# A change to a kernel

A Trainium2 kernel in raw Bass. Each change is traced through the code before it is run; then its result is given, and at the end why.

## The inputs

From the reference program:

~~~python
D_MODEL = 1024
BATCH = 1
SEQ = 512
DEPTH = 2
DEC_BATCH = 8
DEC_SEQ = 16
PAST_LEN = 512
CHUNK = 64
WINDOW = 128
N_WIN_CHUNKS = WINDOW // CHUNK
HEAD_DIM = 64
HEADS_A = 8
KV_HEADS_A = 2
GROUP = HEADS_A // KV_HEADS_A
SWA_SCALE = HEAD_DIM ** -0.5
HEADS_B = 8
Q_LORA = 384
KV_LORA = 128
NOPE_DIM = 64
ROPE_DIM = 32
V_DIM = 64
MLA_SCALE = (NOPE_DIM + ROPE_DIM) ** -0.5
ROPE_THETA = 10000.0
Q_BLOCK = 128
IN_SPLITS = (HEADS_A * HEAD_DIM, KV_HEADS_A * HEAD_DIM, KV_HEADS_A * HEAD_DIM, Q_LORA, KV_LORA, ROPE_DIM)
IN_W = sum(IN_SPLITS)
NUM_BUCKETS = 32
MAX_DIST = 128
D_FF = 2816
CONV_W = 3
ALPHA = (2 * DEPTH) ** 0.25
BETA = (8 * DEPTH) ** -0.25
LN_EPS = 1e-5
RMS_EPS = 1e-6
kernel_name = 'hybrid_swa_mla_convglu_stream_step'
f32 = jnp.float32
_drawn_inputs = setup_inputs
def setup_inputs(seed: int = 0) -> dict:
    key = jax.random.key(seed)
    ks = iter(jax.random.split(key, 32))
    def nrm(shape, scale):
        return jax.random.normal(next(ks), shape, f32) * scale
    L = DEPTH
    return {
        'x_prompt': nrm((BATCH, SEQ, D_MODEL), 1.0),
        'x_sample': nrm((DEC_BATCH, DEC_SEQ, D_MODEL), 1.0),
        'cache_swa_k': nrm((L, DEC_BATCH, WINDOW, KV_HEADS_A, HEAD_DIM), 1.0),
        'cache_swa_v': nrm((L, DEC_BATCH, WINDOW, KV_HEADS_A, HEAD_DIM), 1.0),
        'cache_mla_ckv': nrm((L, DEC_BATCH, PAST_LEN, KV_LORA), 1.0),
        'cache_mla_krope': nrm((L, DEC_BATCH, PAST_LEN, ROPE_DIM), 1.0),
        'state_conv': nrm((L, DEC_BATCH, CONV_W - 1, D_FF), 1.0),
        'rel_bias': nrm((NUM_BUCKETS, HEADS_A), 0.5),
        'w_in': nrm((L, D_MODEL, IN_W), D_MODEL ** -0.5),
        'attn_sinks': nrm((L, HEADS_A), 1.0),
        'q_norm': 1.0 + nrm((L, Q_LORA), 0.02),
        'w_uq': nrm((L, Q_LORA, HEADS_B, NOPE_DIM + ROPE_DIM), Q_LORA ** -0.5),
        'kv_norm': 1.0 + nrm((L, KV_LORA), 0.02),
        'w_uk': nrm((L, KV_LORA, HEADS_B, NOPE_DIM), KV_LORA ** -0.5),
        'w_uv': nrm((L, KV_LORA, HEADS_B, V_DIM), KV_LORA ** -0.5),
        'w_proj_a': nrm((L, HEADS_A * HEAD_DIM, D_MODEL), (HEADS_A * HEAD_DIM) ** -0.5),
        'w_proj_b': nrm((L, HEADS_B * V_DIM, D_MODEL), (HEADS_B * V_DIM) ** -0.5),
        'w_gate': nrm((L, D_MODEL, 2 * D_MODEL), D_MODEL ** -0.5),
        'b_gate': nrm((L, 2 * D_MODEL), 0.02),
        'w_out': nrm((L, D_MODEL, D_MODEL), D_MODEL ** -0.5 * BETA),
        'ln1_g': 1.0 + nrm((L, D_MODEL), 0.02),
        'ln1_b': nrm((L, D_MODEL), 0.02),
        'w_up': nrm((L, D_MODEL, 2 * D_FF), D_MODEL ** -0.5),
        'conv_w': nrm((L, CONV_W, D_FF), CONV_W ** -0.5),
        'conv_b': nrm((L, D_FF), 0.02),
        'w_down': nrm((L, D_FF, D_MODEL), D_FF ** -0.5 * BETA),
        'ln2_g': 1.0 + nrm((L, D_MODEL), 0.02),
        'ln2_b': nrm((L, D_MODEL), 0.02),
    }
def setup_inputs(seed=0):
    import zlib
    import numpy as np
    out = dict(_drawn_inputs(seed))
    spreads = {}
    factors = {'cache_mla_ckv': 2.826,
     'cache_mla_krope': 5.388,
     'rel_bias': 3.221,
     'attn_sinks': 8.0,
     'q_norm': 8.0,
     'kv_norm': 2.977,
     'b_gate': 8.0,
     'conv_b': 8.0}
    for name, (base, spread) in spreads.items():
        noise = np.random.default_rng([zlib.crc32(name.encode()), seed]).standard_normal(out[name].shape)
        drawn = base * np.exp(spread * noise) if base else spread * noise
        out[name] = __import__('jax').numpy.asarray(drawn.astype(out[name].dtype))
    for name, factor in factors.items():
        out[name] = (out[name] * factor).astype(out[name].dtype)
    return out
~~~

## The kernel

This version passes the check below. Parts that the changes do not touch are left out, as marked.

~~~python
from contextlib import ExitStack
import numpy as np
import concourse.bass as bass
from concourse import mybir
F32 = mybir.dt.float32
F32R = mybir.dt.float32r
ALU = mybir.AluOpType
ACT = mybir.ActivationFunctionType
AX = mybir.AxisListType.X
P = 128
DEPTH, D, SEQ, NREQ, TDEC, PAST, CHUNK, WINDOW = 2, 1024, 512, 8, 16, 512, 64, 128
TS = NREQ * TDEC
T = SEQ + TS
HT = T // 2
KD = D // P
HEADS, GROUPS, HD = 8, 2, 64
GH = HEADS // GROUPS
QL, KVL, ROPE, NOPE, VD = 384, 128, 32, 64, 64
KQ = QL // P
# ... lines 20 to 23 left out
ALPHA = (2 * DEPTH) ** 0.25
# ... lines 25 to 39 left out
S_GATE = S_UQ + len(UQ_W)
S_PROJ = S_GATE + KD
S_OUT = S_PROJ + 4
# ... lines 43 to 46 left out
assert NS == S_DN2 + KD and NS % 2 == 0
H_GP = S_GATE
NS_HOST = NS + 4
# ... lines 50 to 57 stand in the diff
J_UP2 = J_DN1 + KD
# ... lines 59 to 64 stand in the diff
USERS = ([(0, 1), (2, 3), (4, 4), (5, 6), (9, 10), (J_KA, J_VA), (J_NOPE + 3,) * 2, (J_ROPE[1],) * 2]
         + [None] * KD + [(J_PROJ + 4 * k + 1, J_PROJ + 4 * k + 3) for k in range(4)]
         + [(before_norm(J_OUT, 2 * k), before_norm(J_OUT, 2 * k + 1)) for k in range(4)]
         + [(J_UP1 + 2 * k, J_UP1 + 2 * k + 1) for k in range(F1)] + [(J_DN1 + k,) * 2 for k in range(KD)]
         + [(J_UP2 + 2 * k, J_UP2 + 2 * k + 1) for k in range(F2)] + [(before_norm(J_DN2, k),) * 2 for k in range(KD)])
# ... lines 70 to 80 left out
UNITS = [("Ap", i, g) for i in range(NB) for g in range(GH // 2)] + [("As", r, 0) for r in range(NREQ)]
# ... lines 82 to 84 left out
    UNITS.append(("Bs", _r, 0))
NU = len(UNITS)
NAP = sum(x[0] == "Ap" for x in UNITS)
# ... lines 88 to 93 stand in the diff
    return 2 + 3 * (u // 4) + min(u % 4, 3)
def gate_behind(u):
    return range(gates_before(u), gates_before(u + 1))
# ... lines 97 to 99 left out
def build(nc, inp, out):
    ctx = ExitStack()
    with ctx:
        def sb(name, shape, dt=F32):
            return ctx.enter_context(nc.sbuf_tensor(name, shape, dt))
        x_hi = sb("x_hi", [P, KD, T], F32R)
        x_lo = sb("x_lo", [P, KD, T], F32R)
# ... lines 107 to 128 left out
        def place(name, at, shape, dt=F32):
            size = int(np.prod(shape[1:]))
            used[0] = max(used[0], at + size)
            with ExitStack() as s:
                if at:
                    s.enter_context(nc.sbuf_tensor("below_" + name, [P, at], F32))
                return s.enter_context(nc.sbuf_tensor(name, shape, dt))
        y_a = place("y_a", 0, [P, GH, T])
# ... lines 137 to 139 left out
        y_b = place("y_b", 4 * T, [P, 4, T])
# ... lines 141 to 187 left out
        o += NB * HEADS * VD
        third_z = [place("third_z%d" % k, o - NB * HEADS * VD + 1024 * k, [P, 1024], F32R) for k in range(2)]
# ... lines 190 to 206 stand in the diff
        std = place("std", 36 * T, [P, T])
        sq = place("sq", 37 * T, [P, 2, T])
# ... lines 209 to 219 left out
        ctx.enter_context(nc.sbuf_tensor("arena", [P, used[0]], F32))
        ps = ctx.enter_context(nc.psum_tensor("ps", [P, 8, 512], F32))
        def sem(name):
            return ctx.enter_context(nc.semaphore(name))
        raw_loaded = [sem("raw_loaded0"), sem("raw_loaded1")]
        raw_free, whi_ready, wlo_ready = sem("raw_free"), sem("whi_ready"), sem("wlo_ready")
        low_made = sem("low_made")
        job_done, job_taken = sem("job_done"), sem("job_taken")
        table_loaded, consts_loaded = sem("table_loaded"), sem("consts_loaded")
        x_loaded = [sem("x_loaded%d" % k) for k in range(4)]
        first_raw = [sem("first_raw%d" % k) for k in range(2)]
        table_once = sem("table_once")
        table_done, table_stored, bias_loaded = sem("table_done"), sem("table_stored"), sem("bias_loaded")
        bias_tab, bias_masked = sem("bias_tab"), sem("bias_masked")
        par_loaded = sem("par_loaded")
        sinks_ready = sem("sinks_ready")
        sq_added = sem("sq_added")
        sq_ready, rms_std, cq_scaled, cq_hi_ready, cq_lo_ready = (
            sem("sq_ready"), sem("rms_std"), sem("cq_scaled"), sem("cq_hi_ready"), sem("cq_lo_ready"))
        ckv_ready, kr_ready = sem("ckv_ready"), sem("kr_ready")
        rotating, qr_ready, exp_table = sem("rotating"), sem("qr_ready"), sem("exp_table")
        bs_loaded = sem("bs_loaded")
        mask_made, rows_loaded = sem("mask_made"), sem("rows_loaded")
        rotated_stored, rotated_loaded = sem("rotated_stored"), sem("rotated_loaded")
        kn_even, kn_odd, v_b_ready = sem("kn_even"), sem("kn_odd"), sem("v_b_ready")
        scores_done, peak_ready, exp_ready, probs_ready = (
            sem("scores_done"), sem("peak_ready"), sem("exp_ready"), sem("probs_ready"))
# ... lines 247 to 253 stand in the diff
        gate_loaded = [sem("gate_loaded%d" % k) for k in range(3)]
        res_ready, first_ready, shift_ready, shifted, sq_made = (
            sem("res_ready"), sem("first_ready"), sem("shift_ready"), sem("shifted"), sem("sq_made"))
        added_d, added_sq, first_half_done = sem("added_d"), sem("added_sq"), sem("first_half_done")
        def by_half(name):
            return [sem(name + "0"), sem(name + "1")]
# ... lines 260 to 264 left out
        ext_ready, conv_ready, gelu_ready, fh_ready, fh_hi_ready, fh_lo_ready = (
            sem("ext_ready"), sem("conv_ready"), sem("gelu_ready"), sem("fh_ready"), sem("fh_hi_ready"),
            sem("fh_lo_ready"))
        ext_clear = sem("ext_clear")
        stored, kv_stored, layer_done = sem("stored"), sem("kv_stored"), sem("layer_done")
        settled = sem("settled")
        y_ready, y_stored = sem("y_ready"), sem("y_stored")
        dve_chain = sem("dve_chain")
# ... lines 273 to 282 left out
        def cols(a):
            return slice(a * HT, (a + 1) * HT)
        def halves(ap):
            return ap.rearrange("p (a n) -> p a n", a=2)
        def pair(n, parts=slice(0, P)):
            k = 2 * (n % 4)
            return ps[parts, k:k + 2, 0:HT]
# ... lines 290 to 293 left out
        def settle(eng):
            eng.sem_inc(settled, 1)
        def turned_copy(u, half):
            kind, i, g = UNITS[u]
            b, bank = u % 2, 4 + half
            if kind == "Ap":
                nk = 1 if i == 0 else 2
                to = probs_t[:, b, :].rearrange("p (k g t q) -> p g t k q", k=2, g=GROUPS, t=2)[:, half, :, 0:nk, :]
# ... lines 302 to 305 left out
            if kind == "Bp":
                nk = i + 1
                to = probs_t[:, b, :].rearrange("p (k h q) -> p k h q", k=4, h=2)[:, 0:nk, half, :]
# ... lines 309 to 315 left out
        def rotary_places(x, half):
            to = x[:, half * QL:(half + 1) * QL].rearrange("p (t k h n) -> p t k h n", t=KQ, k=2, h=4)
            return [to[:, :, k] for k in range(2)]
        def row(t, j):
            if isinstance(j, int):
                return t[:, j, :]
            return t[:, bass.ds(j, 1), :].rearrange("p a n -> p (a n)")
# ... lines 323 to 328 left out
        def _(sp):
# ... lines 330 to 347 left out
            for layer in range(DEPTH):
# ... lines 349 to 476 left out
                def load_cache(r):
                    sp.wait_ge(scores_done, layer * NU + (AS_LAST if r == 0 else BS_UNIT[r - 1]) + 1)
                    settle(sp)
                    if r >= 1:
                        sp.wait_ge(out_done, layer * NU + (AS_LAST if r == 1 else BS_UNIT[r - 2]) + 1)
                        settle(sp)
                    row = lambda name: inp[name][bass.ds(layer * NREQ + r, 1)].rearrange("a p n -> p (a n)")
                    sp.dma_start(ckvc[:, r % 2, :], row("ckvc")).then_inc(bs_loaded, 16)
                    sp.dma_start(ckvc_t[:], row("ckvc_t")).then_inc(bs_loaded, 16)
                    sp.dma_start(krc_t[ROPE:2 * ROPE, :], row("krc_t")).then_inc(bs_loaded, 16)
# ... lines 487 to 505 left out
                sp.wait_ge(out_taken, layer * NU + NU)
# ... lines 507 to 526 left out
                sp.wait_ge(ext_ready, layer * NF + NF)
                settle(sp)
                sp.dma_start(out["tail"][bass.ds(layer, 1)].rearrange("a p f n -> p (a f) n"), tail[:]).then_inc(stored, 16)
# ... lines 530 to 536 stand in the diff
        @block.gpsimd
        def _(pool):
            pool.sem_inc(raw_free, 2)
            def taken_over(slab, layer, made):
                pool.wait_ge(low_made, made)
                pool.wait_ge(whi_ready, layer * (2 * NS) + slab * 2 + 2)
                pool.sem_inc(wlo_ready, 2)
                pool.sem_inc(raw_free, 1)
            def low(s, slab, layer=0, made=0, other=1, slot=None, at=None):
                slot = s % 2 if slot is None else slot
                for half in range(2):
                    c = half_slab(s, half)
                    if half == other and made:
                        if half == 1:
                            pool.wait_ge(wlo_ready, layer * (2 * NS) + slab * 2 + 1)
                        pool.wait_ge(low_made, made)
                        pool.sem_inc(wlo_ready, 1)
                        continue
                    pool.wait_ge(whi_ready, layer * (2 * NS) + slab * 2 + (half + 1))
                    hi, to = (w_hi[:, slot, c], w_lo[:, slot, c]) if at is None else (at[0][:, c], at[1][half][:])
                    pool.tensor_tensor(to, w_raw[:, s % 2, c], hi.bitcast(F32), ALU.subtract).then_inc(wlo_ready, 1)
                pool.wait_ge(wlo_ready, layer * (2 * NS) + slab * 2 + 2)
                pool.sem_inc(raw_free, 1)
            low(0, 0, made=1, other=0)
            low(1, 1)
            taken_over(2, 0, low_count(-1, 0))
            for layer in range(DEPTH):
# ... lines 564 to 567 left out
                def low_rotary(s):
                    for half in range(2):
                        pool.wait_ge(whi_ready, layer * (2 * NS) + s * 2 + (half + 1))
                        for to, src, hi in zip(rotary_places(w_lo[:, s % 2, :], half), rotary_parts(w_raw[:, s % 2, :], half),
                                               rotary_places(w_hi[:, s % 2, :], half)):
                            ins = pool.tensor_tensor(to, src, hi.bitcast(F32), ALU.subtract)
                        ins.then_inc(wlo_ready, 1)
                    pool.wait_ge(wlo_ready, layer * (2 * NS) + s * 2 + 2)
                    pool.sem_inc(raw_free, 1)
# ... lines 577 to 593 left out
        def _(act):
# ... lines 595 to 618 left out
            for layer in range(DEPTH):
                def high(s, i=0, per=0, jper=0, halves_=(0, 1)):
                    slab = s + i * per
# ... lines 622 to 636 left out
                def job(n):
                    act.wait_ge(job_done, layer * NJ + JC + n + 1)
# ... lines 639 to 649 left out
                for k, (n, width) in enumerate(((J_SCQ, QL), (J_SCKV, KVL))):
                    job(n)
                    A(halves(rms[:, k, :]), pair(n), ACT.Sqrt, bias=RMS_EPS, scale=1.0 / width).then_inc(rms_std, 1)
                high(5)
                for k in range(KQ):
                    act.wait_ge(cq_scaled, layer * KQ + k + 1)
                    A(cq_hi[:, k, :], cqz[:, k, :], ACT.Copy).then_inc(cq_hi_ready, 1)
                high(6)
                for k in range(4):
                    job(J_KN + k)
                    A(kb[0:NOPE, 2 * k, :], ps[0:NOPE, 2 * ((J_KN + k) % 4), :], ACT.Copy).then_inc(kn_even, 1)
                for k in range(NB):
                    job(J_V + k)
                    A(v_b[:, k, :], ps[:, 2 * ((J_V + k) % 4), :], ACT.Copy).then_inc(v_b_ready, 1)
# ... lines 664 to 668 left out
                def exps(u):
                    kind, i, g = UNITS[u]
                    b = u % 2
                    act.wait_ge(peak_ready, layer * NU + u + 1)
                    if u >= 2:
                        act.wait_ge(turned, layer * NU + u - 1)
# ... lines 675 to 684 left out
                    elif kind == "Bp":
                        n = (i + 1) * P
                        for k in range(2):
                            ins = A(probs[:, b, k * 512:k * 512 + n], ps[:, 2 * b + k, 0:n], ACT.Exp,
# ... lines 689 to 693 left out
                def turned_half(u):
                    act.wait_ge(turned, layer * NU + u + 1)
                    if u >= 2:
                        act.wait_ge(out_done, layer * NU + u - 1)
                    if u < NAP:
                        A(*turned_copy(u, 1), ACT.Copy)
                    A(*turned_copy(u, 0), ACT.Copy).then_inc(turned_act, 1)
                def take_gate(g):
# ... lines 702 to 704 left out
                    act.wait_ge(gate_done, layer * NG + g + 1)
                    A(logits[:, g % 2, :], ps[:, 7, 0:HT], ACT.Identity,
# ... lines 707 to 712 stand in the diff
                exps(1)
                take_gate(1)
                for u in range(NU):
                    turned_half(u)
                    if u + 2 < NU:
# ... lines 718 to 730 stand in the diff
                    for k in range(2):
                        A(gates[:, j % 3, k, :], gates[:, j % 3, k, :], ACT.Sigmoid).then_inc(gates_ready, 1)
                sigmoids(0)
                sigmoids(1)
                for j in range(KD):
# ... lines 736 to 738 left out
                    A(h_hi[:, j, :], mix_a[:], ACT.Copy).then_inc(h_hi_ready, 1)
                    high(S_PROJ + 2 + j // 2, halves_=(j % 2,))
                def shift(job0):
# ... lines 742 to 753 stand in the diff
                    A(sq[:, k % 2, cols(a)], res[:, k, cols(a)], ACT.Square).then_inc(sq_made_h[a], 1)
                def moments(which, job0, a):
# ... lines 756 to 759 left out
                    else:
                        act.wait_ge(job_done, layer * NJ + JC + job0 + J_SUM + 1)
                    act.wait_ge(added_sq_h[a], base * 2 + 2 if a == 0 else base + 1)
                    A(sq[:, 0, cols(a)], one(job0 + J_SUM, a), ACT.Square, scale=1.0 / D).then_inc(mean_sq[a], 1)
                    A(mean[:, cols(a)], one(job0 + J_SUM, a), ACT.Copy, scale=-1.0 / D).then_inc(mean_ready[a], 1)
                def root(which, a):
# ... lines 766 to 771 stand in the diff
                        A(x_hi[:, k, cols(a)], res[:, k, cols(a)], ACT.Identity, bias=vec[:, v_beta + k:v_beta + k + 1]
                          ).then_inc(xn_hi[a], 1)
                    def output(a, k):
                        act.wait_ge(ln_scaled[a], base * KD + k + 1)
                        A(res[:, k, cols(a)], res[:, k, cols(a)], ACT.Identity, bias=vec[:, v_beta + k:v_beta + k + 1]
# ... lines 777 to 790 left out
                    if third is not None:
                        to, s = third
                        third_high(to, s, layer * (NS * 8) + 8 * (s - s % 2) + 16)
# ... lines 794 to 807 left out
                def feed(j, k, jj, job0, n_first, ahead):
                    act.wait_ge(job_done, layer * NJ + JC + n_first + 2 * jj + 1)
# ... lines 810 to 826 left out
                    A(row(hf_hi, jj), f_h[:], ACT.Copy).then_inc(fh_hi_ready, 1)
# ... lines 828 to 869 left out
        def _(dve):
            chained = [0]
            def link(ins):
                chained[0] += 1
                ins.then_inc(dve_chain, 1)
                dve.wait_ge(dve_chain, chained[0])
# ... lines 876 to 878 left out
            TT, TSC, STT = dve.tensor_tensor, dve.tensor_scalar, dve.scalar_tensor_tensor
# ... lines 880 to 902 left out
            for layer in range(DEPTH):
                restart()
                def job(n):
                    dve.wait_ge(job_done, layer * NJ + JC + n + 1)
                def take(n, to, src=None):
                    job(n)
                    dve.tensor_copy(to, pair(n) if src is None else src).then_inc(job_taken, 1)
# ... lines 910 to 1001 left out
                def peaks(u):
                    kind, i, g = UNITS[u]
                    b = u % 2
                    dve.wait_ge(scores_done, layer * NU + u + 1)
                    if kind == "Ap":
# ... lines 1007 to 1014 left out
                        TT(two(st_d[:, b, :]), two(st_nm[:, b, :]), heads(sink_p[:]), ALU.add).then_inc(peak_ready, 1)
                    elif kind == "As":
# ... lines 1017 to 1020 left out
                        TT(st_d[:, b, 0:1], st_nm[:, b, 0:1], sink_s[:], ALU.add).then_inc(peak_ready, 1)
                    else:
# ... lines 1023 to 1028 left out
                        TSC(st_nm[:, b, 0:m], st_mx[:, b, 0:m], -MLA_SCALE, None, ALU.mult).then_inc(peak_ready, 1)
                def normalise(u):
                    kind, i, g = UNITS[u]
                    b = u % 2
                    dve.wait_ge(exp_ready, layer * NU + u + 1)
                    m = {"Ap": GH, "Bp": 2}.get(kind, 1)
                    if kind[0] == "A":
                        link(TT(st_sum[:, b, 0:m], st_sum[:, b, 0:m], st_es[:, b, 0:m], ALU.add))
                    link(dve.reciprocal(st_ri[:, b, 0:m], st_sum[:, b, 0:m]))
                    n = {"Ap": P if i == 0 else WB, "As": SKEYS, "Bp": (i + 1) * P, "Bs": BKEYS}[kind]
                    for t in range(m):
                        pr = probs[:, b, t * (1024 // m):t * (1024 // m) + n]
                        ins = TSC(pr, pr, st_ri[:, b, t:t + 1], None, ALU.mult)
                    ins.then_inc(probs_ready, 1)
                def turned_half(u):
                    dve.wait_ge(turned, layer * NU + u + 1)
                    if u >= 2:
                        dve.wait_ge(out_done, layer * NU + u - 1)
                    dve.tensor_copy(*turned_copy(u, 1)).then_inc(turned_dve, 1)
                def take_out(u):
                    kind, i, g = UNITS[u]
                    o = ps[:, 6, :]
                    dve.wait_ge(out_done, layer * NU + u + 1)
                    if kind == "Ap":
                        to, src = y_a[:, 2 * g:2 * g + 2, i * P:(i + 1) * P], o[:, 0:2 * P].rearrange("p (t q) -> p t q", t=2)
                    elif kind == "As":
                        s0 = SEQ + i * TDEC
                        dve.tensor_copy(y_a[0:HD, :, s0:s0 + TDEC], o[0:HD, 0:HD].rearrange("p (t q) -> p t q", t=GH))
                        to, src = y_a[HD:P, :, s0:s0 + TDEC], o[HD:P, HD:P].rearrange("p (t q) -> p t q", t=GH)
                    elif kind == "Bp":
                        to, src = y_b[:, g, i * P:(i + 1) * P], o[:, 0:P]
# ... lines 1060 to 1065 stand in the diff
                peaks(1)
                normalise(0)
                for u in range(NU):
                    if u + 2 < NU:
# ... lines 1070 to 1072 left out
                    if u + 1 < NU:
                        normalise(u + 1)
                    if u == 1:
                        dve.wait_ge(rotated_stored, (layer + 1) * 64)
# ... lines 1077 to 1096 stand in the diff
                    TT(h_lo[:, j, :], mix_a[:], h_hi[:, j, :].bitcast(F32), ALU.subtract).then_inc(h_lo_ready, 1)
# ... lines 1098 to 1109 stand in the diff
                    dve.sem_inc(job_taken, 1)
# ... lines 1111 to 1121 stand in the diff
                    else:
                        dve.wait_ge(added_d, base * (KF - 1) + k - 1)
                    TT(sum_d[:], res[:, 0, :] if k == 1 else sum_d[:], res[:, k, :], ALU.add).then_inc(added_d, 1)
                def add_sq(which, k):
                    base = layer * 2 + which
                    dve.wait_ge(sq_made, base * KF + k + 1)
                    if k > 1:
# ... lines 1129 to 1134 stand in the diff
                    TT(sum_d[:, cols(a)], sum_d[:, cols(a)], res[:, KF, cols(a)], ALU.add).then_inc(added_d_h[a], 1)
                def add_sq_half(which, a):
                    base = layer * 2 + which
                    dve.wait_ge(added_sq, base * (KF - 1) + KF - 1)
# ... lines 1139 to 1145 stand in the diff
                    dve.wait_ge(sq_made_h[0], base * 2 + 2)
# ... lines 1147 to 1152 stand in the diff
                    else:
                        job(n)
                    TT(res[:, k, cols(a)], one(n, a), res[:, k, cols(a)], ALU.add).then_inc(shifted_h[a], 1)
                    if a == 1:
# ... lines 1157 to 1162 stand in the diff
                        if a == 0:
                            dve.wait_ge(first_half_done, base * 4 + 4)
                        else:
                            job(job0 + J_SQUARES)
                        STT(std[:, cols(a)], one(job0 + J_SQUARES, a), 1.0 / D, sq[:, 0, cols(a)], ALU.mult, ALU.subtract
                            ).then_inc(var_ready[a], 1)
                        dve.wait_ge(mean_ready[a], base + 1)
                        if a == 1:
                            dve.sem_inc(job_taken, 1)
                            dve.wait_ge(var_ready[1], base + 1)
                            dve.sem_inc(job_taken, 1)
                        centre(a, 0)
                        centre(a, 1)
                    def inverse(a):
                        dve.wait_ge(ln_std[a], base + 1)
                        link(dve.reciprocal(std[:, cols(a)], std[:, cols(a)]))
                    def centre(a, k):
                        TT(res[:, k, cols(a)], res[:, k, cols(a)], mean[:, cols(a)], ALU.add).then_inc(centred[a], 1)
                    def tile(a, k):
                        dve.wait_ge(centred[a], base * KD + k + 1)
                        STT(res[:, k, cols(a)], res[:, k, cols(a)], vec[:, v_gain + k:v_gain + k + 1], std[:, cols(a)],
                            ALU.mult, ALU.mult).then_inc(ln_scaled[a], 1)
                        if k + 2 < KD:
                            centre(a, k + 2)
                    def low(a, k):
                        dve.wait_ge(xn_hi[a], base * KD + (KD + k + 1))
                        STT(x_lo[:, k, cols(a)], res[:, k, cols(a)], vec[:, v_beta + k:v_beta + k + 1],
                            x_hi[:, k, cols(a)].bitcast(F32), ALU.add, ALU.subtract).then_inc(xn_lo[a], 1)
# ... lines 1191 to 1222 left out
                        for k in range(KD):
                            low(1, k)
                        third_low(third, second + 1, layer * (2 * NS) + 2 * second + 3)
# ... lines 1226 to 1243 stand in the diff
                    for k in range(2, KF):
                        before(k + 1)
                        if k == KF - 1:
                            before(KF + 1)
                        last_sum(which, before_norm(job0, k), k)
                        add_d(which, k)
                        add_sq(which, k - 1)
                middle(0, J_OUT, before_0)
# ... lines 1252 to 1254 left out
                def feed(j, jj, job0, n_first):
                    w = lambda c: vec[:, bass.ds(V_CW + c * NF + j, 1)]
                    dve.wait_ge(ext_ready, layer * NF + j + 1)
                    dve.sem_inc(job_taken, 1)
                    link(TSC(f_conv[:, 0:NC_], f_ext[:, 2:EXT], w(2), vec[:, bass.ds(V_CB + j, 1)], ALU.mult, ALU.add))
                    link(STT(f_conv[:, 0:NC_], f_ext[:, 1:EXT - 1], w(1), f_conv[:, 0:NC_], ALU.mult, ALU.add))
                    STT(f_conv[:, 0:NC_], f_ext[:, 0:EXT - 2], w(0), f_conv[:, 0:NC_], ALU.mult, ALU.add
                        ).then_inc(conv_ready, 1)
                    dve.wait_ge(job_done, layer * NJ + JC + n_first + 2 * jj + 2)
                    dve.wait_ge(gelu_ready, layer * NF + j + 1)
                    up = pair(job0 + 1)
                    TT(f_h[:, 0:HT], up[:, 0, :], f_gelu[:, 0:HT], ALU.mult)
                    TT(f_h[:, HT:SEQ], up[:, 1, 0:SEQ - HT], f_gelu[:, HT:SEQ], ALU.mult)
                    link(TT(f_h[:, SEQ:].rearrange("p (r n) -> p r n", r=NREQ),
                            up[:, 1, SEQ - HT:].rearrange("p (r n) -> p r n", r=NREQ),
                            f_gelu[:, SEQ + 2:EXT].rearrange("p (r n) -> p r n", r=NREQ)[:, :, 0:TDEC], ALU.mult))
                    dve.sem_inc(fh_ready, 1)
                    dve.sem_inc(job_taken, 1)
                    dve.wait_ge(fh_hi_ready, layer * NF + j + 1)
                    TT(row(hf_lo, jj), f_h[:], row(hf_hi, jj).bitcast(F32), ALU.subtract).then_inc(fh_lo_ready, 1)
# ... lines 1275 to 1285 left out
                        residual(J_DN1, k, i * 4 + k, J_DN1)
                feed_half(F1, F2, J_UP2)
# ... lines 1288 to 1294 stand in the diff
                        ins.then_inc(first_ready, 1)
                        dve.wait_ge(first_ready, layer * 2 + 2)
                    else:
                        link(ins)
# ... lines 1299 to 1305 stand in the diff
                    for a in range(2):
                        dve.wait_ge(xn_lo[a], layer * (2 * KD) + 3 * KD)
                    dve.wait_ge(stored, layer * (16 * N_STORE) + 16 * N_STORE)
                    dve.sem_inc(layer_done, 1)
        @block.tensor
        def _(pe):
            MM = pe.matmul
            pe.sem_inc(job_done, JC)
            pe.wait_ge(table_loaded, 32)
            MM(ps[0:HEADS, 0, 0:REL], rel_sb[:], hot_sb[:], start=True, stop=True).then_inc(table_done, 1)
            pe.wait_ge(bias_tab, 1)
            for layer in range(DEPTH):
                def start_job(n, i=0, per=0):
                    if n >= 4:
                        pe.wait_ge(job_taken, layer * NJ + (n - 3 + 1) + i * per)
                    else:
                        pe.wait_ge(job_taken, layer * NJ + 1)
# ... lines 1323 to 1327 left out
                def dense(n, s, tile0, tiles, hi, lo, part=None, i=0, jper=0, sper=0, ready=None, at=None):
                    start_job(n, i, jper)
                    if part is not None:
                        weights(s, part % 2, i, sper)
                    out_ = pair(n)
                    for t in range(tiles):
                        if part == 2 and t == tiles // 2:
                            weights(s, 1, i, sper)
                        if ready is not None:
                            ready(t)
                        c = (tile0 + t) * P
                        wh, wl = (w_hi[:, s % 2, c:c + P], w_lo[:, s % 2, c:c + P]) if at is None else (
                            at[0][:, c:c + P], at[1][:, c:c + P])
                        for x, w in ((hi, wh), (lo, wh), (hi, wl)):
                            for a in range(2):
                                ins = MM(out_[:, a, :], w, x[:, t, a * HT:(a + 1) * HT],
                                         start=t == 0 and w is wh and x is hi, stop=t == tiles - 1 and w is wl)
                    ins.then_inc(job_done, 1)
# ... lines 1346 to 1363 left out
                def four(n, s, before, first=False, at=None):
                    at = [(w_hi[:, k, :], [w_lo[:, k, 0:1024], w_lo[:, k, 1024:2048]]) for k in range(2)] if at is None else at
                    def part(j, t, low):
                        hi, lows = at[j // 2]
# ... lines 1368 to 1565 left out
                def gate_half(h):
# ... lines 1567 to 1573 left out
                    for t in range(4 * q, 4 * q + 4):
                        c0 = (which * KD + t) * P
                        wh, wl = w_hi[:, j % 2, c0:c0 + P], w_lo[:, j % 2, c0:c0 + P]
                        for x, w in ((x_hi, wh), (x_lo, wh), (x_hi, wl)):
                            ins = MM(ps[:, 7, 0:HT], w, x[:, t, a * HT:(a + 1) * HT],
                                     start=t == 0 and w is wh and x is x_hi, stop=t == KD - 1 and w is wl)
# ... lines 1580 to 1583 left out
                pe.wait_ge(job_taken, layer * NJ + J_ROPE[1] + 2)
# ... lines 1585 to 1588 left out
                for u in range(NU):
                    if u + 2 < NU:
# ... lines 1591 to 1593 left out
                        gate_half(2 * g)
                        gate_half(2 * g + 1)
# ... lines 1596 to 1601 stand in the diff
                for h in range(HEADS):
                    hp = slice(h % 2 * VD, (h % 2 + 1) * VD)
# ... lines 1604 to 1622 stand in the diff
                            (job0 + J_SQUARES, added_sq_h[a], sum_sq, sq_made_h[a], sq[:, 1, cols(a)])):
                        if a == 0:
                            start_job(n)
                            pe.wait_ge(added, base * 2 + 2)
                            MM(one(n, a), ones[:], rest[:, cols(a)], start=True, stop=True).then_inc(first_half_done, 1)
                            continue
                        pe.wait_ge(added, base + 1)
                        MM(one(n, a), ones[:], rest[:, cols(a)], start=True, stop=False)
                        pe.wait_ge(made, base * 2 + 2)
                        MM(one(n, a), ones[:], last, start=False, stop=True).then_inc(job_done, 1)
                def last_jobs(which, job0, nt, hi, lo, slab, tile0, part):
                    for a, k in ((0, KF), (0, KF + 1), (1, KF), (1, KF + 1)):
                        n, s = before_norm(job0, k), slab(k)
# ... lines 1636 to 1638 left out
                        for t in range(nt):
# ... lines 1640 to 1643 left out
                            for x, w in ((hi, wh), (lo, wh), (hi, wl)):
                                ins = MM(one(n, a), w, x[:, t, cols(a)],
# ... lines 1646 to 1649 left out
                for k in range(KF):
                    dense(before_norm(J_OUT, k), S_OUT + k // 2, (k % 2) * KD, KD, h_hi, h_lo, k % 2,
                          ready=(lambda t: pe.wait_ge(h_lo_ready, layer * KD + t + 1)) if k == 0 else None)
# ... lines 1653 to 1663 left out
                def down_half(s0, job0, nf):
                    settle(pe)
                    with pe.Fori(0, 2) as i:
                        for k in range(4):
                            dense(job0 + k, s0 + k, 0, nf, hf_hi, hf_lo, 2, i=i, jper=4, sper=4,
                                  ready=(lambda t: rows(t, 0)) if k == 0 else None)
# ... lines 1670 to 1678 left out
                for k in range(KF):
                    dense(before_norm(J_DN2, k), S_DN2 + k, 0, F2, hf_hi, hf_lo, 2,
                          ready=(lambda t: rows(t, F1)) if k == 0 else None)
# ... lines 1682 to 1686 left out
def slabs_of(w_in, w_uq, w_gate, w_proj_a, w_proj_b, w_out, w_up, w_down):
# ... lines 1688 to 1698 left out
    def slab(*parts):
# ... lines 1700 to 1725 left out
    half = ROPE // 2
# ... lines 1727 to 1749 left out
def kernel(x_prompt, x_sample, cache_swa_k, cache_swa_v, cache_mla_ckv, cache_mla_krope, state_conv,
# ... lines 1751 to 1782 left out
    inp = {k[3:]: nc.dram_tensor(k, v.shape, mybir.dt.from_np(v.dtype), kind="ExternalInput").ap()
# ... lines 1784 to 1801 left out
~~~

## The check

Each version is built for the chip and then run in the instruction-level simulator with its race detector on. The run must end, and the outputs must be finite and agree with the reference within bounds. A version can fail by a data race, a semaphore race, a deadlock, NaN or inf, wrong values, a read of memory that it has not written, or a refusal by the build. The simulator fills memory that was never written with NaN and refuses most reads of bytes that still belong to an earlier tile.

## Change 1, to the kernel above

~~~diff
--- before.py
+++ after.py
@@ -50,8 +50,8 @@
 J_CQ, J_CKV, J_KR, J_QA0, J_SCQ, J_SCKV, J_QA2, J_KA, J_VA = 0, 3, 4, 5, 7, 8, 9, 12, 13
 J_WUK, J_KN, J_V, J_VN, J_CN, J_NOPE, J_LAT, J_TOK = 11, 14, 18, 22, 23, 24, 30, 31
 J_ROPE = (28, 29)
-J_UV = 32
-J_PROJ = J_UV + 1
+J_FIRST, J_UV = 32, 33
+J_PROJ = J_UV
 J_OUT = J_PROJ + 2 * KD
 J_UP1 = J_OUT + KD + 3
 J_DN1 = J_UP1 + 2 * F1
@@ -59,6 +59,8 @@
 J_DN2 = J_UP2 + 2 * F2
 NJ = J_DN2 + KD + 3
 JC = 3
+def proj_job(j, k):
+    return J_PROJ + 2 * j + k if j + k else J_FIRST
 def before_norm(job0, k):
     return job0 + k + (k >= 2)
 J_SHIFT, J_SUM, J_SQUARES = 2, KD + 1, KD + 2
@@ -88,6 +90,7 @@
 BS_UNIT = [u for u, x in enumerate(UNITS) if x[0] == "Bs"]
 B_FIRST = min(u for u, x in enumerate(UNITS) if x[0][0] == "B")
 AS_LAST = max(u for u, x in enumerate(UNITS) if x[0] == "As")
+YA_HIGH = [B_FIRST + 3 + 3 * k for k in range(3)]
 NG = 4 * KD
 assert NU % 4 == 0 and NG == 2 + 3 * NU // 4
 def gates_before(u):
@@ -190,17 +193,17 @@
         third_u = [place("third_u%d" % k, at, [P, 2048], F32R) for k, at in enumerate((o - NB * HEADS * VD, 28 * T))]
         first_hi = place("first_hi", 10 * T, [P, 2048], F32R)
         first_lo = [place("first_lo%d" % k, at, [P, 1024], F32R) for k, at in enumerate((10 * T + 2048, 40 * T))]
-        h_hi = place("h_hi", 0, [P, KD, T], F32R)
-        h_lo = place("h_lo", KD * T, [P, KD, T], F32R)
-        ya_hi = place("ya_hi", 16 * T, [P, 4, T], F32R)
-        ya_lo = place("ya_lo", 20 * T, [P, 4, T], F32R)
-        yb_hi = place("yb_hi", 24 * T, [P, 4, T], F32R)
-        yb_lo = place("yb_lo", 28 * T, [P, 4, T], F32R)
-        gates = place("gates", 32 * T, [P, 3, 2, T])
-        mix_a = place("mix_a", 38 * T, [P, T])
-        mix_b = place("mix_b", 39 * T, [P, T])
+        h_hi = place("h_hi", 4 * T, [P, KD, T], F32R)
+        h_lo = place("h_lo", 12 * T, [P, KD, T], F32R)
+        ya_hi = place("ya_hi", 31 * T, [P, 4, T], F32R)
+        ya_lo = place("ya_lo", 0, [P, 4, T], F32R)
+        yb_hi = place("yb_hi", 20 * T, [P, 4, T], F32R)
+        yb_lo = place("yb_lo", 24 * T, [P, 4, T], F32R)
+        mix_a = place("mix_a", 28 * T, [P, T])
+        mix_b = place("mix_b", 29 * T, [P, T])
+        gates = place("gates", 35 * T, [P, 3, 2, T])
         x_in = place("x_in", 16 * T, [P, KD, T])
-        res = place("res", 16 * T, [P, KD, T])
+        res_of = [place("res_out", 20 * T, [P, KD, T]), place("res_down", 16 * T, [P, KD, T])]
         mean = place("mean", 34 * T, [P, T])
         sum_d = place("sum_d", 35 * T, [P, T])
         sum_sq = place("sum_sq", 36 * T, [P, T])
@@ -247,7 +250,7 @@
         turned, turned_act, turned_dve, out_done, out_taken = (
             sem("turned"), sem("turned_act"), sem("turned_dve"), sem("out_done"), sem("out_taken"))
         yb_hi_ready, ya_hi_ready, ya_lo_ready = sem("yb_hi_ready"), sem("ya_hi_ready"), sem("ya_lo_ready")
-        yb_lo_ready = sem("yb_lo_ready")
+        yb_lo_ready, uv_taken = sem("yb_lo_ready"), sem("uv_taken")
         gates_ready, mixed, h_hi_ready, h_lo_ready = sem("gates_ready"), sem("mixed"), sem("h_hi_ready"), sem("h_lo_ready")
         gate_done, gate_taken = sem("gate_done"), sem("gate_taken")
         gate_stored = [sem("gate_stored%d" % k) for k in range(2)]
@@ -530,7 +533,7 @@
             for a in range(2):
                 for k in range(KD):
                     sp.wait_ge(y_ready, a * KD + k + 1)
-                    sp.dma_start(out["y_t"][:, k, cols(a)], res[:, k, cols(a)]).then_inc(y_stored, 16)
+                    sp.dma_start(out["y_t"][:, k, cols(a)], res_of[1][:, k, cols(a)]).then_inc(y_stored, 16)
             sp.wait_ge(y_stored, 32 * KD)
             sp.wait_ge(stored, 16 * DEPTH * N_STORE)
             sp.wait_ge(kv_stored, 32 * DEPTH)
@@ -707,6 +710,9 @@
                       bias=vec[:, V_BG + m % 2 * KD + m // 2:V_BG + m % 2 * KD + m // 2 + 1]).then_inc(gate_taken, 1)
                     if g % 2 == 1:
                         high(S_GATE + 2 + m // 2, halves_=(m % 2,))
+                def ya_high(k):
+                    act.wait_ge(out_taken, layer * NU + AS_LAST + 1)
+                    A(ya_hi[:, k, :], y_a[:, k, :], ACT.Copy).then_inc(ya_hi_ready, 1)
                 take_gate(0)
                 act.wait_ge(exp_table, layer + 1)
                 exps(0)
@@ -718,13 +724,11 @@
                         exps(u + 2)
                     for g in gate_behind(u):
                         take_gate(g)
-                act.wait_ge(out_taken, layer * NU + AS_LAST + 1)
+                    if u in YA_HIGH:
+                        ya_high(YA_HIGH.index(u))
+                ya_high(3)
                 for k in range(4):
-                    if k == 0:
-                        act.wait_ge(out_taken, layer * NU + NU)
-                    A(ya_hi[:, k, :], y_a[:, k, :], ACT.Copy).then_inc(ya_hi_ready, 1)
-                for k in range(4):
-                    act.wait_ge(job_taken, layer * NJ + J_UV + 2)
+                    act.wait_ge(uv_taken, layer + 1)
                     A(yb_hi[:, k, :], y_b[:, k, :], ACT.Copy).then_inc(yb_hi_ready, 1)
                 def sigmoids(j):
                     act.wait_ge(gate_loaded[j % 3], layer * (16 * ((KD - j % 3 + 2) // 3)) + 16 * (j // 3 + 1))
@@ -742,12 +746,14 @@
                     act.wait_ge(job_done, layer * NJ + JC + job0 + J_SHIFT + 1)
                     A(halves(mean[:]), pair(job0 + J_SHIFT), ACT.Copy, scale=-1.0 / P).then_inc(shift_ready, 1)
                 def square(which, k):
+                    res = res_of[which]
                     base = layer * 2 + which
                     act.wait_ge(shifted, base * KF + k + 1)
                     if k >= 2:
                         act.wait_ge(added_sq, base * (KF - 1) + max(k - 2, 1))
                     A(sq[:, k % 2, :], res[:, k, :], ACT.Square).then_inc(sq_made, 1)
                 def square_half(which, a, k):
+                    res = res_of[which]
                     base = layer * 2 + which
                     act.wait_ge(shifted_h[a], base * 2 + k - KF + 1)
                     act.wait_ge(added_sq, base * (KF - 1) + k - 2)
@@ -766,6 +772,7 @@
                     act.wait_ge(var_ready[a], layer * 2 + which + 1)
                     A(std[:, cols(a)], std[:, cols(a)], ACT.Sqrt, bias=LN_EPS).then_inc(ln_std[a], 1)
                 def norm(which, job0, v_beta, ahead0, ahead1, third=None):
+                    res = res_of[which]
                     base = layer * 2 + which
                     def tile(a, k):
                         act.wait_ge(ln_scaled[a], base * KD + k + 1)
@@ -1060,6 +1067,9 @@
                     else:
                         to, src = q_lat[:, i, :], o[:, 0:P]
                     dve.tensor_copy(to, src).then_inc(out_taken, 1)
+                def ya_low(k):
+                    dve.wait_ge(ya_hi_ready, layer * 4 + k + 1)
+                    TT(ya_lo[:, k, :], y_a[:, k, :], ya_hi[:, k, :].bitcast(F32), ALU.subtract).then_inc(ya_lo_ready, 1)
                 dve.wait_ge(sinks_ready, layer * 2 + 2)
                 dve.wait_ge(bias_masked, layer * 2 + 2)
                 peaks(0)
@@ -1077,20 +1087,25 @@
                         dve.wait_ge(kv_stored, (layer + 1) * 32)
                     if u >= 1:
                         take_out(u - 1)
+                    if u - 1 in YA_HIGH:
+                        ya_low(YA_HIGH.index(u - 1))
                 take_out(NU - 1)
-                for k in range(4):
-                    dve.wait_ge(ya_hi_ready, layer * 4 + k + 1)
-                    TT(ya_lo[:, k, :], y_a[:, k, :], ya_hi[:, k, :].bitcast(F32), ALU.subtract).then_inc(ya_lo_ready, 1)
-                take(J_UV, y_b[:, :, SEQ:], ps[:, 2 * (J_UV % 4), :].rearrange("p (k n) -> p k n", k=4))
+                ya_low(3)
+                job(J_UV)
+                dve.tensor_copy(y_b[:, :, SEQ:], ps[:, 2 * (J_UV % 4), :].rearrange("p (k n) -> p k n", k=4)
+                                ).then_inc(uv_taken, 1)
                 for k in range(4):
                     dve.wait_ge(yb_hi_ready, layer * 4 + k + 1)
                     TT(yb_lo[:, k, :], y_b[:, k, :], yb_hi[:, k, :].bitcast(F32), ALU.subtract).then_inc(yb_lo_ready, 1)
                 for j in range(KD):
                     for k, to in ((0, mix_a), (1, mix_b)):
                         dve.wait_ge(gates_ready, layer * (2 * KD) + 2 * j + k + 1)
-                        job(J_PROJ + 2 * j + k)
-                        TT(halves(to[:]), pair(J_PROJ + 2 * j + k), halves(gates[:, j % 3, k, :]), ALU.mult
-                           ).then_inc(job_taken, 1)
+                        n = proj_job(j, k)
+                        job(n)
+                        TT(halves(to[:]), pair(n), halves(gates[:, j % 3, k, :]), ALU.mult).then_inc(job_taken, 1)
+                        if n == J_FIRST:
+                            dve.wait_ge(uv_taken, layer + 1)
+                            dve.sem_inc(job_taken, 1)
                     dve.wait_ge(job_taken, layer * NJ + J_PROJ + 2 * j + 3)
                     TT(mix_a[:], mix_a[:], mix_b[:], ALU.add).then_inc(mixed, 1)
                     dve.wait_ge(h_hi_ready, layer * KD + j + 1)
@@ -1098,12 +1113,13 @@
                     dve.wait_ge(h_lo_ready, layer * KD + j + 1)
                 def residual(n, k, j, n_loop):
                     dve.wait_ge(job_done, layer * NJ + JC + n_loop + j + 1)
-                    r = row(res, j)
+                    r = row(res_of[1], j)
                     STT(halves(r), halves(row(x_hi, j).bitcast(F32)), ALPHA, pair(n + k), ALU.mult, ALU.add
                         ).then_inc(job_taken, 1)
                     dve.wait_ge(job_taken, layer * NJ + n_loop + j + 2)
                     STT(r, row(x_lo, j).bitcast(F32), ALPHA, r, ALU.mult, ALU.add).then_inc(res_ready, 1)
                 def take_shift(which, job0):
+                    res = res_of[which]
                     base = layer * 2 + which
                     dve.wait_ge(job_taken, layer * NJ + job0 + J_SHIFT + 1)
                     dve.wait_ge(shift_ready, base + 1)
@@ -1111,11 +1127,13 @@
                     for k in range(2):
                         TT(res[:, k, :], res[:, k, :], mean[:], ALU.add).then_inc(shifted, 1)
                 def last_sum(which, n, k):
+                    res = res_of[which]
                     job(n)
                     TT(halves(res[:, k, :]), pair(n), halves(res[:, k, :]), ALU.add).then_inc(shifted, 1)
                     dve.wait_ge(shifted, (layer * 2 + which) * KF + k + 1)
                     dve.sem_inc(job_taken, 1)
                 def add_d(which, k):
+                    res = res_of[which]
                     base = layer * 2 + which
                     if k == 1:
                         dve.wait_ge(shifted, base * KF + 2)
@@ -1129,6 +1147,7 @@
                         dve.wait_ge(added_sq, base * (KF - 1) + k - 1)
                     TT(sum_sq[:], sq[:, 0, :] if k == 1 else sum_sq[:], sq[:, k % 2, :], ALU.add).then_inc(added_sq, 1)
                 def add_d_half(which, a):
+                    res = res_of[which]
                     base = layer * 2 + which
                     dve.wait_ge(added_d, base * (KF - 1) + KF - 1)
                     dve.wait_ge(shifted_h[a], base * 2 + 1)
@@ -1139,7 +1158,7 @@
                     dve.wait_ge(sq_made_h[a], base * 2 + 1)
                     TT(sum_sq[:, cols(a)], sum_sq[:, cols(a)], sq[:, 0, cols(a)], ALU.add).then_inc(added_sq_h[a], 1)
                 def add_last(which):
-                    base, c = layer * 2 + which, cols(0)
+                    base, c, res = layer * 2 + which, cols(0), res_of[which]
                     dve.wait_ge(shifted_h[0], base * 2 + 2)
                     dve.wait_ge(added_d_h[0], base * 2 + 1)
                     TT(sum_d[:, c], sum_d[:, c], res[:, KD - 1, c], ALU.add).then_inc(added_d_h[0], 1)
@@ -1147,6 +1166,7 @@
                     dve.wait_ge(added_sq_h[0], base * 2 + 1)
                     TT(sum_sq[:, c], sum_sq[:, c], sq[:, 1, c], ALU.add).then_inc(added_sq_h[0], 1)
                 def last_sum_half(which, n, a, k):
+                    res = res_of[which]
                     base = layer * 2 + which
                     if a == 0:
                         dve.wait_ge(first_half_done, base * 4 + k - KF + 1)
@@ -1157,6 +1177,7 @@
                         dve.wait_ge(shifted_h[1], base * 2 + k - KF + 1)
                         dve.sem_inc(job_taken, 1)
                 def norm(which, job0, v_gain, v_beta, second, third):
+                    res = res_of[which]
                     base = layer * 2 + which
                     def variance(a):
                         dve.wait_ge(mean_sq[a], base + 1)
@@ -1226,18 +1247,18 @@
                 for k in range(2):
                     n = before_norm(J_OUT, k)
                     job(n)
-                    STT(halves(res[:, k, :]), halves(x_hi[:, k, :].bitcast(F32)), ALPHA, pair(n), ALU.mult, ALU.add
+                    STT(halves(res_of[0][:, k, :]), halves(x_hi[:, k, :].bitcast(F32)), ALPHA, pair(n), ALU.mult, ALU.add
                         ).then_inc(job_taken, 1)
                     dve.wait_ge(job_taken, layer * NJ + n + 2)
-                    ins = STT(res[:, k, :], x_lo[:, k, :].bitcast(F32), ALPHA, res[:, k, :], ALU.mult, ALU.add)
+                    ins = STT(res_of[0][:, k, :], x_lo[:, k, :].bitcast(F32), ALPHA, res_of[0][:, k, :], ALU.mult, ALU.add)
                     if k == 0:
                         ins.then_inc(first_ready, 1)
                     else:
                         link(ins)
                         take_shift(0, J_OUT)
                 def before_0(k):
-                    link(STT(res[:, k, :], x_hi[:, k, :].bitcast(F32), ALPHA, mean[:], ALU.mult, ALU.add))
-                    link(STT(res[:, k, :], x_lo[:, k, :].bitcast(F32), ALPHA, res[:, k, :], ALU.mult, ALU.add))
+                    link(STT(res_of[0][:, k, :], x_hi[:, k, :].bitcast(F32), ALPHA, mean[:], ALU.mult, ALU.add))
+                    link(STT(res_of[0][:, k, :], x_lo[:, k, :].bitcast(F32), ALPHA, res_of[0][:, k, :], ALU.mult, ALU.add))
                 def middle(which, job0, before):
                     add_d(which, 1)
                     before(2)
@@ -1288,7 +1309,7 @@
                 dve.wait_ge(res_ready, layer * KD + KD)
                 for k in range(2):
                     n = before_norm(J_DN2, k)
-                    r = res[:, k, :]
+                    r = res_of[1][:, k, :]
                     job(n)
                     ins = TT(halves(r), pair(n), halves(r), ALU.add)
                     if k == 0:
@@ -1299,7 +1320,7 @@
                     dve.sem_inc(job_taken, 1)
                     if k == 1:
                         take_shift(1, J_DN2)
-                middle(1, J_DN2, lambda k: link(TT(res[:, k, :], res[:, k, :], mean[:], ALU.add)))
+                middle(1, J_DN2, lambda k: link(TT(res_of[1][:, k, :], res_of[1][:, k, :], mean[:], ALU.add)))
                 restart()
                 norm(1, J_DN2, V_G2, V_B2, NS + 1, third_z)
                 if layer < LAST:
@@ -1596,6 +1617,12 @@
                     if u >= 1:
                         values(u - 1)
                 values(NU - 1)
+                def proj(j, k):
+                    slab, half = divmod(j, 2)
+                    hi, lo, made = ((ya_hi, ya_lo, ya_lo_ready), (yb_hi, yb_lo, yb_lo_ready))[k]
+                    dense(proj_job(j, k), S_PROJ + slab, half * KD + 4 * k, 4, hi, lo, None if k else half,
+                          ready=(lambda t: pe.wait_ge(made, layer * 4 + t + 1)) if j == 0 else None)
+                proj(0, 0)
                 pe.wait_ge(out_taken, layer * NU + NU)
                 pe.wait_ge(gate_taken, layer * NG + NG + 1)
                 start_job(J_UV)
@@ -1604,19 +1631,19 @@
                     ins = MM(ps[hp, 2 * (J_UV % 4), h // 2 * TS:(h // 2 + 1) * TS], uv[:, h * VD:(h + 1) * VD],
                              q_lat[:, :, h * TDEC:(h + 1) * TDEC], start=True, stop=True)
                 ins.then_inc(job_done, 1)
-                for j in range(KD):
-                    k, half = divmod(j, 2)
-                    dense(J_PROJ + 2 * j, S_PROJ + k, half * KD, 4, ya_hi, ya_lo, half,
-                          ready=(lambda t: pe.wait_ge(ya_lo_ready, layer * 4 + t + 1)) if j == 0 else None)
-                    dense(J_PROJ + 2 * j + 1, S_PROJ + k, half * KD + 4, 4, yb_hi, yb_lo, None,
-                          ready=(lambda t: pe.wait_ge(yb_lo_ready, layer * 4 + t + 1)) if j == 0 else None)
+                proj(0, 1)
+                for j in range(1, KD):
+                    proj(j, 0)
+                    proj(j, 1)
                 def sums(which, job0, k):
+                    res = res_of[which]
                     base = layer * 2 + which
                     if k == 1:
                         start_job(job0 + J_SHIFT)
                         pe.wait_ge(first_ready, base + 1)
                         full(job0 + J_SHIFT, ones[:], res[:, 0, :]).then_inc(job_done, 1)
                 def half_sums(which, job0, a):
+                    res = res_of[which]
                     base = layer * 2 + which
                     for n, added, rest, made, last in (
                             (job0 + J_SUM, added_d_h[a], sum_d, shifted_h[a], res[:, KD - 1, cols(a)]),
~~~

### Trace

1. Hunks in order.
 - Job numbers: `J_FIRST, J_UV = 32, 33`, `J_PROJ = J_UV`; `proj_job` maps (0,0) to 32 and every other pair to 33+2j+k.
 - `YA_HIGH`: three units at which ya_hi is made early.
 - Arena: h_hi, h_lo, ya_hi, ya_lo, yb_hi, yb_lo, mix_a, mix_b and gates move; `res` becomes `res_of` (20T for out, 16T for down).
 - New semaphore `uv_taken`.
 - sp: the y_t store uses `res_of[1]`.
 - ACT: `ya_high(k)` inside the unit loop; yb_hi waits on `uv_taken`.
 - DVE: `ya_low(k)` inside the loop; the J_UV copy increments `uv_taken` instead of job_taken; the mix loop gains a `sem_inc(job_taken, 1)` after J_FIRST.
 - `res` renames on ACT, DVE and PE.
 - PE: `proj(0, 0)` moves ahead of the J_UV matmuls.

2. Job numbering. proj gives 32, 34, 35, 36, ..., 33+14+1 = 48. With J_UV = 33, all of 32 to 48 are used once. Formerly J_UV = 32 and J_PROJ = 33 gave the same 17 jobs, and J_OUT = 33+16 = 49 both times. No job is skipped or doubled.

3. Banks. `pair(n)` uses 2*(n%4): 32 → 0,1; 33 → 2,3; 34 → 4,5; 35 → 6,7; 36 → 0,1. Can proj(0,0) write banks 0,1 while attention still reads them? In attention they hold even units' scores (`ps[:, 2 * b + k, ...]`). UNITS has 8 Ap, 8 As, and, by `NG == 2 + 3 * NU // 4` with NG = 32, NU = 40. The last even unit is 38. The DVE normalises unit 38 only after `exp_ready` for it, and the out copies of later units hang on that chain. In addition `ya_lo_ready` 4, needed by proj(0,0), comes after `take_out(NU - 1)`. The first matmul, at t = 0, needs only ya_lo_ready 1, but it follows values(39), which consumes the turned probabilities of unit 39; ACT produces half of these after exps(38). The precise waits inside values are left out. Nothing printed contradicts the order.

4. Deadlock through `ya_low`? With B_FIRST = 16 (8 Ap and 8 As come first, then the B units), YA_HIGH = 19, 22, 25. The DVE runs ya_low(0) in its trip u = 20, after normalise(21), and waits for ya_hi_ready 1. ACT does ya_high(0) in its trip 19, after exps(21). exps(21) needs peaks(21), which the DVE did in trip 19. ya_high(0) needs out_taken 16, from take_out(15) in DVE trip 16. Trips 22 and 25 repeat this. At the end ya_high(3) follows ACT's loop and ya_low(3) follows take_out(39); values(39) is issued before proj(0,0). No cycle is seen.

5. In-place ya_lo. `ya_lo` at 0 covers y_a at 0..4T exactly. ya_low(k) reads and writes tile k element by element, and ACT's read of y_a[k] is finished because of `dve.wait_ge(ya_hi_ready, layer * 4 + k + 1)`. The operands are SBUF on VectorE. This closes.

6. h_hi at 4T..12T covers y_b at 4T..8T. The first h_hi write follows `mixed`, which the DVE signals after all yb_lo instructions; those read y_b after yb_hi. Closed by that queue order together with the mixed chain. mean at 34T lies on ya_hi tile 3, but is written only after the J_SHIFT job, later than every proj matmul in PE order. res_out at 20T..28T lies on yb_hi and yb_lo; the first write follows `job(n)` of J_OUT, after all proj jobs. That also holds.

7. Attention tensors at 31T..41T and third_u[0]'s address rest on left-out lines. ya_hi tiles 0 to 2 during B units, tile 3 before out_taken NU, and gates at 35T..41T cannot be tested against them.

8. uv_taken: one DVE increment per layer; ACT waits layer+1. `res_of` names: which = 0 and 1 match the J_OUT and J_DN2 uses; residual and the y store use index 1. No mismatch.

9. job_taken near J_FIRST. After n is taken the count is n+2 (`dve.wait_ge(job_taken, layer * NJ + n + 2)` confirms this). So at the end of attention it stands at 33: jobs 0 to 31 plus one. J_UV no longer adds to it. The mix loop then does, for j = 0, k = 0:
 `TT(halves(to[:]), pair(n), ..., ALU.mult).then_inc(job_taken, 1)`
 `dve.wait_ge(uv_taken, layer + 1)`
 `dve.sem_inc(job_taken, 1)`
 Totals: 34, 35, then k = 1 gives 36, which equals `J_PROJ + 2 * j + 3` = 36. The count is right.

10. Is the sem_inc ordered behind the TT? The wait is on uv_taken, which the earlier J_UV copy raised; ACT already waited on it to make yb_hi, and the DVE waited on yb_hi_ready. So it is met at once and says nothing of the TT. The Trainium skill (PSUM) states that a sequencer-only increment waits only for earlier instructions to be dispatched, not completed. So the sem_inc may land before the TT's own increment, and the value 34 can come from either.

11. Who waits for 34? `start_job(n)` waits layer*NJ + n - 2. Job 35 waits 33, already met. Job 36, `proj(1, 1)`, waits 34 and writes banks 0,1, the banks that the J_FIRST TT reads. If sem_inc supplies 34, PE may overwrite those banks under the TT. Job 37 waits 35, which needs both. The 34 wait is therefore one that two increments can meet.

12. Does some other chain order them? Before job 36 PE runs jobs 34 and 35, which need yb_lo_ready 4 and ya_lo. All of those DVE increments come before the TT, none after it. In practice the TT would be long finished by then, but nothing states it.

13. The remaining code guards this pattern: take_shift waits `job_taken, ... J_SHIFT + 1` before its sem_inc, last_sum waits `shifted`, the norm waits `var_ready[1]`, and pool's `low` waits wlo_ready before its own sem_inc on that semaphore. Here the line that would play that part waits on another semaphore.

14. Weighing. The dataflow and counts agree, and no deadlock shows. The fault is the unordered pair of increments on job_taken in each layer, present on every schedule for the race detector; its consequence would be a PSUM conflict on banks 0,1. Overlaps in left-out layout lines are a lesser possibility. The forecast is a semaphore race on job_taken at the wait of job 36.

Verdict before the run: it fails with a semaphore race (chance of passing: 15 in 100).

### Result

The version failed with a semaphore race.

~~~text
SemaphoreRace: PE (I-9952) waits for semaphore $107 job_taken >= 34, which can be met by DVE (I-4974) (incremented it to 34) and also by DVE (I-4974) (incremented it to 34), DVE (I-4976) (incremented it to 35), DVE (I-4979) (incremented it to 36): on hardware the wait may pass after either.
~~~

## Trying a fix

Steps 10 and 11 found this: I-4974 fits the J_FIRST product, I-4976 the bare increment behind it and I-4979 the k = 1 product; job 36 waits for 34. The bare increment must wait for the product's own 34 on job_taken.

~~~diff
--- before.py
+++ after.py
@@ -1106,4 +1106,5 @@
                         if n == J_FIRST:
                             dve.wait_ge(uv_taken, layer + 1)
+                            dve.wait_ge(job_taken, layer * NJ + J_FIRST + 2)
                             dve.sem_inc(job_taken, 1)
                     dve.wait_ge(job_taken, layer * NJ + J_PROJ + 2 * j + 3)
~~~

In layer 0 the new wait is for 32 + 2 = 34, which only the J_FIRST product can complete. The increments to 35 and 36 then follow it, and the totals stay the same. The wait depends on no later PE job, so it adds no cycle. The remaining risk is a second fault hidden so far, likely an overlap of the moved tensors with attention tensors whose lines are left out. Chance of passing: 77 in 100.

The patched version passed the check.

The run confirms that with the wait for `J_FIRST + 2` the check passes, the early `proj(0, 0)` and the moved tensors included; the patched version was not run on a chip. It cures the fault. The DVE now takes up the mix_b product only once the J_FIRST product has completed. The `uv_taken` wait beside it, already met through yb_hi_ready, stays.

## Why change 1 failed

The deciding rule comes from the Trainium skill (PSUM): a sequencer-only increment waits for earlier instructions to be dispatched, not completed. Where neither a wait for the product nor a drain stands before it, a count that such an increment can raise in place of the product's own therefore does not tell that the product is done, and a chip could overwrite or collide in banks 0 and 1 (not run). In the passing kernel the job_taken increments at this place sat on the copy or the TT itself.

The trace in hindsight. Steps 9 to 11 decided it: the counts 33, 34, 35 and 36, job 36's wait for 34, and banks 0 and 1 all recount correctly. Step 12 is unsupported in "In practice the TT would be long finished by then": the TT itself waits on gates_ready, while jobs 34 and 35 ask job_taken only for 32 and 33 and read yb_lo and ya_lo tiles that are made before the TT, so PE can stand at job 36 before the TT starts. Steps 3, 4 and 7 leaned on left-out lines (the waits in values, the order of UNITS, the layout). The patched version keeps those lines, and its run in the simulator found no fault in them, which does not prove each reading of them.

To carry over. When a bare `sem_inc` follows an instruction that carries its own increment of the same semaphore, check each wait that counts the one increment and not the other. The uncounted increment is safe if it is ordered after that wait, or after the increments that the wait counts. Here `uv_taken` tells that the J_UV copy is done, but the wait of job 36 counts the J_FIRST product, and nothing ordered the `sem_inc` after that.
